# A change to a kernel

A Trainium2 kernel in raw Bass. Each change is traced through the code before it is run; then its result is given, and at the end why.

## The inputs

From the reference program:

~~~python
D_MODEL = 1024
BATCH = 1
SEQ = 512
DEPTH = 2
N_MIXERS = 4
HEAD_DIM = 64
ROPE_THETA = 500000.0
ROT_DIM = HEAD_DIM // 4
Q_BLOCK = 128
A_HEADS = 16
A_KV_HEADS = 4
A_WINDOW = 128
B_HEADS = 16
B_Q_RANK = 384
B_KV_RANK = 256
B_NOPE = 64
B_ROPE = 32
B_V = 64
C_HEADS = 16
C_KV_HEADS = 4
C_CMP_LEN = 32
C_CMP_STRIDE = 16
C_CMP_HIDDEN = 128
C_SEL_LEN = 64
C_N_SEL = 16
C_WINDOW = 512
D_HEADS = 8
D_SUB = 64
M_GROUPS = 4
M_PER_GROUP = 8
M_EXPERTS = M_GROUPS * M_PER_GROUP
M_TOPK = 2
M_HIDDEN = 512
LN_EPS = 1e-5
RMS_EPS = 1e-6
D_MIX = D_MODEL
N_GROUPS = 4
GROUP_WIDTH = D_MIX // N_GROUPS
N_HEADS_GROUP = GROUP_WIDTH // HEAD_DIM
CONF_KERNEL = 31
SHORT_KERNEL = 3
FFN_KERNEL = 3
D_FF = 2816
BLOCK_Q = 128
RET_CHUNK = 128
ROPE_BASE = 10000.0
NORM_EPS = 1e-6
N_IN_SLICES = 12
D_IN = N_IN_SLICES * GROUP_WIDTH
_drawn_inputs = setup_inputs
def setup_inputs(seed=0):
    out = dict(first_inputs(seed))
    for name, value in second_inputs(seed + 1).items():
        if name != "x":
            out[name + "_2"] = value
    return out
def setup_inputs(seed=0):
    import zlib
    import numpy as np
    out = dict(_drawn_inputs(seed))
    spreads = {}
    factors = {'b_q_norm': 7.01, 'b_kv_norm': 3.987, 'conf_dw_b_2': 2.848, 'conf_ln_b_2': 5.999}
    for name, (base, spread) in spreads.items():
        noise = np.random.default_rng([zlib.crc32(name.encode()), seed]).standard_normal(out[name].shape)
        drawn = base * np.exp(spread * noise) if base else spread * noise
        out[name] = jnp.asarray(drawn.astype(out[name].dtype))
    for name, factor in factors.items():
        out[name] = (out[name] * factor).astype(out[name].dtype)
    return out
~~~

## The kernel

This version passes the check below. Parts that the changes do not touch are left out, as marked.

~~~python
import math
from contextlib import ExitStack
import numpy as np
import concourse.bass as bass
from concourse import mybir
F32, BF16, I32, U32 = mybir.dt.float32, mybir.dt.bfloat16, mybir.dt.int32, mybir.dt.uint32
F32R = mybir.dt.float32r
ALU = mybir.AluOpType
ACT = mybir.ActivationFunctionType
AX = mybir.AxisListType
P = 128
SEQ = 512
D = 1024
NT = SEQ // P
ND = D // P
HD = 64
# ... lines 17 to 24 left out
SLOTS = 64
BELOW, WHOLE_PART = 63.0 / 128.0, 1.5 * 2.0 ** 23
MAX_BLOCKS = EXPERTS + SEQ * TOPK // SLOTS
COLS = MAX_BLOCKS + 2
MORE_COLS = COLS - (EXPERTS - 1)
# ... lines 30 to 32 left out
NO_ROW = 4096
# ... lines 34 to 44 left out
C_ICOL = C_I32 + 32
C_ISLOT = C_ICOL + COLS
C_TOK = C_ISLOT + P
C_HALF = C_TOK + NT
C_MASKA = C_HALF + 1
C_MASKS = C_MASKA + 2 * P
C_END = C_MASKS + P
# ... lines 52 to 66 left out
def constants():
# ... lines 68 to 73 left out
    c[:, C_BLK:C_BLK + P] = (i[:, None] // HD == i[None, :] // HD) / float(HD)
# ... lines 75 to 78 left out
    c[:, C_ICOL:C_ICOL + COLS] = np.arange(COLS)
    c[:, C_ISLOT:C_ISLOT + P] = i % SLOTS
    c[:, C_TOK:C_TOK + NT] = i[:, None] + P * np.arange(NT)
    c[:, C_HALF] = NO_ROW + i // SLOTS
# ... lines 83 to 117 left out
class Core:
    def __init__(self, nc, a, out):
        self.nc, self.a, self.out, self.stale = nc, a, out, []
        self.resid = nc.alloc_sbuf_tensor("resid", [P, NT, D], F32)
        self.cst = nc.alloc_sbuf_tensor("cst", [P, C_END], F32)
# ... lines 123 to 125 left out
        self.rankb = nc.alloc_sbuf_tensor("rankb", [P, 2, P], BF16)
        self.ps = nc.alloc_psum_tensor("ps", [P, 8, 512], F32)
    def attention_buffers(self, st):
        self.hT, self.ring = st.sb("hT", [P, ND, SEQ]), st.sb("ring", [P, 6, 2048])
# ... lines 130 to 133 left out
    @property
    def early(self):
        return self.hT[:, :, :].rearrange("p (n a) s -> p n (a s)", n=2)
    def sweep(self, loads, work, products):
        sems = [s for st in self.stale for s in st.sems]
        half = -(-len(sems) // 2)
        with self.nc.Block(no_gpsimd_drain=True) as block:
            @block.sync
            def _(sp):
                loads(sp)
            @block.scalar
            def _(act):
                work(act)
            @block.tensor
            def _(pe):
                products(pe)
            @block.gpsimd
            def _(pool):
                for s in sems[:half]:
                    pool.sem_clear(s)
            @block.vector
            def _(dve):
                for s in sems[half:]:
                    dve.sem_clear(s)
        self.free_stale()
    def free_stale(self):
        for st in self.stale:
            st.sem_ctx.close()
        self.stale = []
    def run_on(self, pe, n):
        for _ in range(n):
            pe.matmul(self.ps[:, 6, :], self.ident, self.cst[:, 0:512], start=True, stop=True)
    def const(self, at, n=P):
        return self.cst[:, at:at + n]
    @property
    def ident(self):
        return self.const(C_ID)
def rope_tile(k, dve, link, raw, rot, tables, tmp, rotated):
    link(dve.tensor_tensor(tmp[:, 0, :], raw, tables[:, 0, :], ALU.mult))
    dve.wait_ge(*rotated)
    link(dve.tensor_tensor(tmp[:, 1, :], rot, tables[:, 1, :], ALU.mult))
class Split:
    def __init__(self, st, name, shape):
        self.hi, self.lo = st.sb(name + "_hi", shape, F32R), st.sb(name + "_lo", shape, F32R)
def split_matmul(pe, out, stationary, moving, first, last):
    pe.matmul(out, stationary[0], moving[0], start=first, stop=False)
    pe.matmul(out, stationary[0], moving[1], start=False, stop=False)
    return pe.matmul(out, stationary[1], moving[0], start=False, stop=last)
class Plan:
    def __init__(self, k, name, at):
        self.nc, self.name, self.at = k.nc, name, at
    def put(self, name, kb, shape, dt=F32):
        end = int(kb * 1024) + math.prod(shape[1:]) * (2 if dt == BF16 else 4)
        assert int(kb * 1024) % 32 == 0 and self.at + end <= self.nc.sbuf_usable_end, (name, self.at + end)
        return self.nc.alloc_sbuf_tensor_at(f"{self.name}_{name}", shape, dt, offset=self.at + int(kb * 1024))
    def split(self, name, hi_kb, lo_kb, shape):
        return self.put(name + "_hi", hi_kb, shape, F32R), self.put(name + "_lo", lo_kb, shape, F32R)
    def row(self, kb, tensors):
        out, at = [], int(kb * 1024)
        for name, shape, dt in tensors:
            out.append(self.put(name, at / 1024, shape, dt))
            at += -(-math.prod(shape[1:]) * (2 if dt == BF16 else 4) // 32) * 32
        return out
# ... lines 197 to 204 stand in the diff
        self.xs = plan.put("xs", xs_kb, [SLOTS, D])
        f, u, b = F32, U32, BF16
        self.w, = plan.row(first_kb, [("rw", [P, ND, NL], f)])
        (self.gl, self.gm, self.gi, self.ge, self.gs, self.gw, self.gf, self.ohg, self.picked, self.el, self.em, self.ei,
         self.ratio, self.den, self.ef, self.oh, self.oht, self.nb, self.ends, self.rank_f, self.blk_f, self.slot_f, self.base_f, self.val,
         self.tok, self.exp_f) = plan.row(then_kb, [
            ("gl", [P, NT, 8], f), ("gm", [P, NT, 8], f), ("gi", [P, NT, 8], u),
            ("ge", [P, NT, GROUPS], f), ("gs", [P, NT], f), ("gw", [P, NT], f), ("gf", [P, NT], f), ("ohg", [P, NT, GROUPS], f),
            ("picked", [P, NT, PER_GROUP, GROUPS], f), ("el", [P, NT, PER_GROUP], f), ("em", [P, NT, 8], f), ("ei", [P, NT, 8], u),
# ... lines 214 to 248 stand in the diff
        act.wait_ge(self.shifted, 1)
        act.activation(self.ge[:, :, :], self.ge[:, :, :], ACT.Exp).then_inc(self.expd, 1)
        act.wait_ge(self.ratioed, 1)
        act.activation(self.ratio[:, :], self.ratio[:, :], ACT.Exp).then_inc(self.expd, 1)
    def choose(self, k, dve, link, r):
        x = self
        lg = k.ps[:, 0, :].rearrange("p (t c) -> p t c", t=NT)
        link(dve.memset(x.gl[:, :, :], NEG))
        link(dve.memset(x.start[:, 0:1], float(EXPERTS)))
        dve.wait_ge(x.made, NT)
        link(dve.tensor_copy(x.gl[:, :, 0:GROUPS], lg[:, :, 0:GROUPS]))
        link(each(dve.max(x.gm[:, t, :], x.gl[:, t, :]) for t in range(NT)))
        link(each(dve.max_index(x.gi[:, t, :], x.gm[:, t, :], x.gl[:, t, :]) for t in range(NT)))
        dve.tensor_tensor(x.ge[:, :, :], x.gl[:, :, 0:GROUPS], x.gm[:, :, 0:1].to_broadcast([P, NT, GROUPS]), ALU.subtract).then_inc(x.shifted, 1)
        link(dve.tensor_copy(x.gf[:, :], x.gi[:, :, 0]))
        link(dve.tensor_tensor(x.ohg[:, :, :], k.cst[:, C_I32:C_I32 + GROUPS].unsqueeze(1).to_broadcast([P, NT, GROUPS]),
                               x.gf[:, :].unsqueeze(2).to_broadcast([P, NT, GROUPS]), ALU.is_equal))
        link(each(dve.tensor_tensor(x.picked[:, t], lg[:, t, GROUPS:NL].rearrange("p (g e) -> p e g", g=GROUPS),
                                    x.ohg[:, t, :].unsqueeze(1).to_broadcast([P, PER_GROUP, GROUPS]), ALU.mult) for t in range(NT)))
        link(dve.tensor_reduce(x.el[:, :, :], x.picked[:, :, :, :], AX.X, ALU.add))
        link(each(dve.max(x.em[:, t, :], x.el[:, t, :]) for t in range(NT)))
        link(each(dve.max_index(x.ei[:, t, :], x.em[:, t, :], x.el[:, t, :]) for t in range(NT)))
        dve.tensor_tensor(x.ratio[:, :], x.em[:, :, 1], x.em[:, :, 0], ALU.subtract).then_inc(x.ratioed, 1)
        link(dve.tensor_copy(x.ef[:, :, :], x.ei[:, :, 0:TOPK].rearrange("p t c -> p c t")))
        link(dve.scalar_tensor_tensor(x.ef[:, :, :], x.gf[:, :].unsqueeze(1).to_broadcast([P, TOPK, NT]), float(PER_GROUP), x.ef[:, :, :], ALU.mult, ALU.add))
        link(dve.tensor_tensor(x.oht[:, :, :], k.const(C_I32, 32).unsqueeze(1).to_broadcast([P, 8, EXPERTS]),
                               x.ef[:, :, :].rearrange("p c t -> p (c t)").unsqueeze(2).to_broadcast([P, 8, EXPERTS]), ALU.is_equal))
        dve.tensor_copy(x.oh[:, :, :], x.oht[:, :, :]).then_inc(x.chosen, 1)
        link(each(dve.tensor_scalar(x.tok[:, 4 * c:4 * c + 4], k.const(C_TOK, NT), k.cst[:, C_TOK:C_TOK + 1], float(-NO_ROW), ALU.subtract, ALU.add)
                  for c in range(TOPK)))
        link(each(dve.tensor_scalar(x.val[:, 4 * c:4 * c + 4], x.tok[:, 4 * c:4 * c + 4], 2.0, float(NO_ROW + 2 * SEQ * c), ALU.mult, ALU.add)
                  for c in range(TOPK)))
    def lay(self, k, dve, link, r):
        x = self
        dve.wait_ge(x.ranked, 1)
        link(dve.tensor_scalar(x.nb[:, :], k.ps[:, 2, 0:32], 1.0 / SLOTS, -1.0 / SLOTS - BELOW, ALU.mult, ALU.add))
        link(dve.tensor_scalar(x.nb[:, :], x.nb[:, :], WHOLE_PART, -WHOLE_PART, ALU.add, ALU.add))
# ... lines 286 to 291 stand in the diff
        link(dve.tensor_reduce(x.base_f[:, :], big, AX.X, ALU.add))
        link(dve.tensor_scalar(x.blk_f[:, :], x.rank_f[:, :], 1.0 / SLOTS, -BELOW, ALU.mult, ALU.add))
        link(dve.tensor_scalar(x.blk_f[:, :], x.blk_f[:, :], WHOLE_PART, -WHOLE_PART, ALU.add, ALU.add))
        link(dve.scalar_tensor_tensor(x.slot_f[:, :], x.blk_f[:, :], -float(SLOTS), x.rank_f[:, :], ALU.mult, ALU.add))
# ... lines 296 to 319 stand in the diff
        link(dve.tensor_tensor(r.weight[:, 0, :], x.gw[:, :], x.den[:, :], ALU.mult))
        link(dve.tensor_tensor(r.weight[:, 1, :], r.weight[:, 0, :], x.ratio[:, :], ALU.mult))
        dve.wait_ge(x.done, 3)
    def first_rows(self, pool, normed, r):
        pool.wait_ge(normed, NT)
        pool.memset(self.xs[:, :], 0.0).then_inc(self.emptied, 1)
        pool.wait_ge(self.emptied, 1)
        pool.wait_ge(self.x_out, 16 * NT)
        pool.wait_ge(self.done, 1)
        pool.indirect_dma_start(out=self.xs[:, :], out_offset=None, in_=r.x_dram,
                                in_offset=bass.IndirectOffsetOnAxis(ap=r.take[0:SLOTS, 0:1], axis=0),
                                bounds_check=SEQ - 1, oob_is_err=False).then_inc(r.rows_in, 16)
    def list_experts(self, k, dve, link, r, listed):
        x = self
        link(dve.tensor_tensor(x.le[:, :, :], x.end[0:1, :].unsqueeze(1).to_broadcast([1, MORE_COLS, EXPERTS]),
                               k.cst[0:1, C_ICOL + EXPERTS - 1:C_ICOL + COLS].unsqueeze(2).to_broadcast([1, MORE_COLS, EXPERTS]), ALU.is_le))
        link(dve.tensor_reduce(x.exp_f[:, :], x.le[:, :, :], AX.X, ALU.add))
        link(dve.tensor_copy(r.expert[:, EXPERTS - 1:], x.exp_f[:, :]))
        dve.tensor_copy(r.expert[:, EXPERTS - 1:EXPERTS], k.cst[0:1, C_ICOL + EXPERTS - 1:C_ICOL + EXPERTS]).then_inc(listed, 1)
def own(k, pe, t):
    for half in range(2):
        pe.matmul(k.ps[:, 2 * t + half, :], k.ident, k.resid[:, t, half * 512:(half + 1) * 512], start=True, stop=False)
class AfterMix:
    def __init__(self, st, plan, name, gain_kb, small_kb):
        self.gain, self.shift = plan.put(name + "gain", gain_kb, [P, D]), plan.put(name + "shift", gain_kb + 4, [P, D])
        self.stats, self.mv, self.lnv, self.rs, self.eps = plan.row(small_kb, [
            (name + n, shape, F32) for n, shape in (("stats", [P, NT, 2, 6]), ("mv", [P, NT, 2]), ("lnv", [P, NT]), ("rs", [P, NT]), ("eps", [P, 1]))])
        (self.gain_in, self.out_made, self.evacuated, self.counted, self.var_ready, self.logged, self.rooted, self.gained, self.normed) = (
            st.sem(name + n) for n in ("gain_in", "out_made", "evacuated", "counted", "var_ready", "logged", "rooted", "gained", "normed_x"))
    def load_gains(self, k, sp, layer, n):
        sp.dma_start(self.gain[:, :], k.a["ln_g"][layer, n:n + 1, :].to_broadcast([P, D])).then_inc(self.gain_in, 16)
        sp.dma_start(self.shift[:, :], k.a["ln_b"][layer, n:n + 1, :].to_broadcast([P, D])).then_inc(self.gain_in, 16)
    def add(self, k, dve, t, half, bank):
        n = 2 * t + half
        part = k.resid[:, t, half * 512:(half + 1) * 512]
        dve.wait_ge(self.out_made, n + 1)
        dve.scalar_tensor_tensor(part, part, ALPHA, k.ps[:, bank, :], ALU.mult, ALU.add).then_inc(self.evacuated, 1)
        dve.wait_ge(self.evacuated, n + 1)
        dve.bn_stats(self.stats[:, t, half, :], part).then_inc(self.counted, 1)
        if half:
            dve.wait_ge(self.counted, n + 1)
            dve.bn_aggr(self.mv[:, t, :], self.stats[:, t, :, :]).then_inc(self.var_ready, 1)
    def stats_of_sum(self, k, dve, t):
        for half in range(2):
            dve.bn_stats(self.stats[:, t, half, :], k.ps[:, 2 * t + half, :]).then_inc(self.counted, 1)
        dve.wait_ge(self.counted, 2 * t + 2)
        dve.bn_aggr(self.mv[:, t, :], self.stats[:, t, :, :]).then_inc(self.var_ready, 1)
    def root(self, act, t):
        act.wait_ge(self.var_ready, t + 1)
        act.activation(self.lnv[:, t:t + 1], self.mv[:, t, 1:2], ACT.Ln, bias=self.eps[:, 0:1]).then_inc(self.logged, 1)
        act.wait_ge(self.logged, t + 1)
        act.activation(self.rs[:, t:t + 1], self.lnv[:, t:t + 1], ACT.Exp, scale=-0.5).then_inc(self.rooted, 1)
    def norm(self, k, dve, t):
        self.centre(k, dve, t, k.resid[:, t, :])
        self.finish(k, dve, t)
    def centre(self, k, dve, t, src):
        if t == 0:
            dve.wait_ge(self.gain_in, 32)
        dve.wait_ge(self.var_ready, t + 1)
        dve.scalar_tensor_tensor(k.resid[:, t, :], src, self.mv[:, t, 0:1], self.gain[:, :], ALU.subtract, ALU.mult).then_inc(self.gained, 1)
    def finish(self, k, dve, t):
        x = k.resid[:, t, :]
        dve.wait_ge(self.rooted, t + 1)
        dve.wait_ge(self.gained, t + 1)
        dve.scalar_tensor_tensor(x, x, self.rs[:, t:t + 1], self.shift[:, :], ALU.mult, ALU.add).then_inc(self.normed, 1)
# ... lines 385 to 391 stand in the diff
                ins.then_inc(rt.turned, 1)
class Collect:
    def __init__(self, st, plan, rows_kb, diag_kb, before):
        self.before = before
        self.rows = [plan.put(f"rows{t}", kb, [P, TOPK, D]) for t, kb in enumerate(rows_kb)]
        self.diag = plan.put("diag", diag_kb, [P, TOPK, NT, P])
        self.y_in = [st.sem(f"y{t}") for t in range(NT)]
        self.spread, self.collected = st.sem("spread"), st.sem("collected")
    def load(self, sp, t):
        src = self.before.y_dram.rearrange("(c t p h) d -> t p c (h d)", c=TOPK, p=P, h=2)[t]
        sp.dma_start(self.rows[t][:, :, :], src).then_inc(self.y_in[t], 16)
    def diagonals(self, k, act):
        for t in range(NT):
            for c in range(TOPK):
                ins = act.activation(self.diag[:, c, t, :], k.ident, ACT.Copy, scale=self.before.weight[:, c, t:t + 1])
        ins.then_inc(self.spread, 1)
    def add(self, k, pe, t):
        pe.wait_ge(self.spread, 1)
        pe.wait_ge(self.y_in[t], 16)
        for half in range(2):
            for c in range(TOPK):
                ins = pe.matmul(k.ps[:, 2 * t + half, :], self.diag[:, c, t, :], self.rows[t][:, c, half * 512:(half + 1) * 512], start=False, stop=c == TOPK - 1)
# ... lines 414 to 420 stand in the diff
def window_layer(k, base, layer, r, weights):
    st = Stage(k.nc, "win")
    plan = Plan(k, "win", base)
    x = plan.split("x", 0, 16, [P, ND, SEQ])
    ring = [plan.split(f"w{n}", 32 + 16 * n, 40 + 16 * n, [P, 2048]) for n in range(3)]
    second_out = plan.split("w_o2", 16, 24, [P, 2048])
    raw = plan.put("raw", 80, [P, 2, 2048])
    o = plan.split("o", 96, 112, [P, ND, SEQ])
    qT, kT, v = plan.put("q", 128, [P, ND, SEQ]), plan.put("k", 144, [P, 2, SEQ]), plan.put("v", 148, [P, NT, GW])
    probs, probsT = plan.put("probs", 152, [P, 2, 4, 2 * P]), plan.put("probsT", 160, [P, 2, 4 * P])
    bare, tmp, tables = plan.put("bare", 164, [P, 2, SEQ]), plan.put("tmp", 168, [P, 2, SEQ]), plan.put("tables", 172, [P, 2, SEQ])
    am = AfterMix(st, plan, "m", 164, 181)
    rt = Routing(st, plan, k.hT, 160, 164, 172, 168, 178.5, 174.375)
    sinks, mx, nm, sm, es, rd = plan.row(181.5, [("sinks", [P, A_HEADS], F32)] + [(n, [P, 2, 4], F32) for n in ("mx", "nm", "sm", "es", "rd")])
    (ident_in, cst_in, tab_in, sink_in, cast, x_turned, x_hi, x_lo, hi_made, lo_made, proj, v_kept, bare_kept, rotated, placed, scored, maxed,
     expd, normed, turned, turned_kept, mixed, o_hi, o_lo, cleared, half_hi, half_lo, chain) = (st.sem(n) for n in (
        "ident_in", "cst_in", "tab_in", "sink_in", "cast", "x_turned", "x_hi", "x_lo", "hi_made", "lo_made", "proj", "v_kept", "bare_kept",
        "rotated", "placed", "scored", "maxed", "expd", "normed", "turned", "turned_kept", "mixed", "o_hi", "o_lo", "cleared", "half_hi", "half_lo", "chain"))
    x_in, loaded = [st.sem(f"x{t}") for t in range(NT)], [st.sem(f"loaded{n}") for n in range(2)]
    a = k.a
    K, V, Q, O = 0, 1, 2, 6
    pieces = [ring[p % 3] for p in range(6)] + [ring[0], ring[1], second_out, ring[2]]
    view = lambda p, pattern, **kw: [y[:, :].rearrange(pattern, **kw) for y in pieces[p]]
    laid = lambda p, y: y.rearrange("p (x g d) -> p g x d", g=2, d=HD) if Q <= p < O else y
    as_read = lambda p: raw[:, p % 2, :].rearrange("p (g x d) -> p g x d", g=2, d=HD) if Q <= p < O else raw[:, p % 2, :]
    tile_banks = lambda t: k.ps[:, 2 * t:2 * t + 2, :].rearrange("p b c -> p (b c)")
    by_column = lambda t: tile_banks(t).rearrange("p (j c) -> p j c", j=ND)
    cols = lambda t: slice(t * P, (t + 1) * P)
    units = WIN_UNITS
    width = lambda n: P if n == 0 else 2 * P
    pair = lambda u: 0 if u < 6 else 2 * ((u + 1) % 2)
    heads = lambda u: k.ps[:, pair(u):pair(u) + 2, :].rearrange("p b (i w) -> p (b i) w", i=2)
    tile_of = lambda u, i: 4 * units[u][1] + 2 * units[u][2] + i
    out_bank = lambda t, half: {(2, 1): 2, (3, 0): 3}.get((t, half), 7)
    bare_unit = lambda q: (0, 1, 7, 2, 7, 2, 7, 2, 7, 2)[q]
    with k.nc.Block(no_gpsimd_drain=True) as block:
        @block.sync
        def _(sp):
            def load(p):
                if p >= 2:
                    sp.wait_ge(lo_made, p - 1)
                dst = raw[:, p % 2, :]
                if p < Q:
                    sp.dma_start(dst.rearrange("p (j c) -> p j c", j=ND),
                                 a["a_w_in"][0, :, 1024 + p * GW:1024 + (p + 1) * GW].rearrange("(j p) c -> p j c", p=P)).then_inc(loaded[p % 2], 16)
                elif p < O:
                    gp, half = (p - Q) // 2, (p - Q) % 2
                    for g in range(2):
                        at = HD * (8 * gp + 4 * g + 2 * half)
                        sp.dma_start(dst.rearrange("p (g j c) -> p g j c", g=2, j=ND)[:, g],
                                     a["a_w_in"][0, :, at:at + 2 * HD].rearrange("(j p) c -> p j c", p=P)).then_inc(loaded[p % 2], 16)
                else:
                    gp, half = (p - O) // 2, (p - O) % 2
                    for g in range(2):
                        row = HD * (8 * gp + 4 * g + 2 * half)
                        sp.dma_start(raw[HD * g:HD * g + HD, p % 2, :].rearrange("d (i n) -> d i n", i=2),
                                     a["a_w_o"][0, row:row + 2 * HD, :].rearrange("(i d) n -> d i n", i=2)).then_inc(loaded[p % 2], 16)
            def x_tile(t):
                sp.dma_start(k.resid[:, t, :], a["x"][0, t * P:(t + 1) * P, :]).then_inc(x_in[t], 16)
            def keep_rows(t):
                sp.wait_ge(am.normed, t + 1)
                sp.dma_start(r.x_dram[t * P:(t + 1) * P, :], k.resid[:, t, :]).then_inc(rt.x_out, 16)
            sp.dma_start(k.cst[:, 0:P], a["k_cst"][:, 0:P]).then_inc(ident_in, 16)
# ... lines 484 to 489 left out
            sp.dma_start(k.cst[:, P:], a["k_cst"][:, P:]).then_inc(cst_in, 16)
            sp.dma_start(tables[:, :, :], a["k_ropea"]).then_inc(tab_in, 16)
            sp.dma_start(sinks[:, :], a["a_sinks"][0:1, :].to_broadcast([P, A_HEADS])).then_inc(sink_in, 16)
# ... lines 493 to 511 left out
            sp.wait_ge(rt.x_out, 16 * NT)
# ... lines 513 to 518 left out
        def _(pe):
# ... lines 520 to 524 left out
            def key_tile(i, part):
                hi, lo = view(K, "p (j c) -> p j c", j=ND)
                for j in range(ND):
                    if j == ND // 2:
                        pe.wait_ge(lo_made, K + 1)
                    ins = split_matmul(pe, k.ps[:, i, part], [y[:, j, i * P:(i + 1) * P] for y in (hi, lo)], [y[:, j, part] for y in x], j == 0, j == ND - 1)
# ... lines 531 to 536 left out
            def query_tile(m, part):
                if m % 2 == 0 and part == 0:
                    pe.wait_ge(lo_made, Q + m // 2 + 1)
                if part == 0 and m >= 2:
# ... lines 541 to 543 left out
                for j in range(4 * part, 4 * part + 4):
                    ins = split_matmul(pe, k.ps[:, bare_unit(2 + m), :], [y[:, j, i, :] for y in (hi, lo)], [y[:, j, :] for y in x],
                                       j == 0, j == ND - 1)
                if part:
                    ins.then_inc(proj, 1)
            def rotate(q):
# ... lines 550 to 552 left out
                pe.matmul(k.ps[:, 6 if q < 2 else 3, :], k.const(C_RA), bare[:, q % 2, :], start=True, stop=True).then_inc(rotated, 1)
            def scores(u):
# ... lines 555 to 557 left out
                if u >= 7:
                    pe.wait_ge(expd, u - 1)
                elif u and u < 6:
                    pe.wait_ge(expd, u)
                for g in range(2):
                    pe.matmul(k.ps[:, pair(u) + g, :].rearrange("p (i c) -> p i c", i=2)[:, :, 0:w], k.identb[:, :],
                              k.maskab[:, 2 * P - w:2 * P].unsqueeze(1).to_broadcast([P, 2, w]), start=True, stop=False)
# ... lines 565 to 570 left out
            def turn(u):
# ... lines 572 to 580 left out
                ins.then_inc(turned, 1)
# ... lines 582 to 686 left out
            rt.logits(k, pe, 0)
            out_part(3, 2)
            out_part(3, 3)
            rt.logits(k, pe, 1)
            am.turn(k, pe, rt, 2)
            rt.logits(k, pe, 2)
            am.turn(k, pe, rt, 3)
            rt.logits(k, pe, 3)
            rt.rank_and_list(k, pe)
        @block.scalar
        def _(act):
# ... lines 698 to 700 left out
            def high(p):
# ... lines 702 to 705 left out
                act.activation(laid(p, pieces[p][0][:, :]), as_read(p), ACT.Copy).then_inc(hi_made, 1)
# ... lines 707 to 713 left out
            def exps(u):
# ... lines 715 to 717 left out
                if u >= 2:
                    act.wait_ge(turned, u - 1)
# ... lines 720 to 723 left out
                ins.then_inc(expd, 1)
            def keep_turned(u):
                nk = width(units[u][0]) // P
                act.wait_ge(turned, u + 1)
# ... lines 728 to 794 left out
            copy = lambda dst, src: act.activation(dst, src, ACT.Copy)
            for t in range(2):
                for half in range(2):
                    take_turned(k, copy, act, rt, t, half)
            am.root(act, 2)
            for half in range(2):
                take_turned(k, copy, act, rt, 2, half)
            am.root(act, 3)
            take_turned(k, copy, act, rt, 3, 0)
            rt.exps(act)
        @block.vector
        def _(dve):
# ... lines 807 to 810 left out
            def low(p):
                dve.wait_ge(hi_made, p + 1)
                hi, lo = pieces[p]
                dve.tensor_tensor(laid(p, lo[:, :]), as_read(p), laid(p, hi[:, :].bitcast(F32)), ALU.subtract).then_inc(lo_made, 1)
# ... lines 815 to 830 left out
            def norms(u):
                w, b = width(units[u][0]), u % 2
                dve.wait_ge(expd, u + 1)
# ... lines 834 to 855 left out
            dve.tensor_copy(k.maskab[:, :], k.const(C_MASKA, 2 * P)).then_inc(cast, 1)
            dve.tensor_copy(k.masksb[:, :], k.const(C_MASKS)).then_inc(cast, 1)
            dve.tensor_copy(k.rankb[:, 0, :], k.const(C_TRIRANK)).then_inc(cast, 1)
            dve.tensor_copy(k.rankb[:, 1, :], k.const(C_ONE)).then_inc(cast, 1)
# ... lines 860 to 923 left out
class Routes:
    def __init__(self, nc, name):
        self.weight = nc.alloc_sbuf_tensor(f"{name}_weight", [P, TOPK, NT], F32)
        self.take = nc.alloc_sbuf_tensor(f"{name}_take", [P, COLS], I32)
        self.put = nc.alloc_sbuf_tensor(f"{name}_put", [P, COLS], I32)
        self.expert = nc.alloc_sbuf_tensor(f"{name}_expert", [1, COLS], I32)
# ... lines 930 to 944 left out
    def load(self, sp, layer, s, e, before, chunks=range(6)):
# ... lines 946 to 975 left out
def experts(k, layer, r, rt, weights, early, held):
    st = Stage(k.nc, f"moe{layer}")
    xs, xsT = rt.xs, st.sb("xsT", [P, ND, SLOTS])
    silu, hid, hidT, ys = st.sb("silu", [P, 256]), st.sb("hid", [P, 256]), st.sb("hidT", [P, 2, P]), st.sb("ys", [P, 512])
    take, put = st.sb("take", [SLOTS, 1], I32), st.sb("put", [P, 1], I32)
    (take_set, put_set, rows_turned, xsT_kept, silued, hid_kept, hid_turned, hidT_kept, ys_kept, tick_sp, tick_pool, tick_pe, chain, expert_set, grown) = (
        st.sem(n) for n in ("take_set", "put_set", "rows_turned", "xsT_kept", "silued", "hid_kept", "hid_turned", "hidT_kept",
# ... lines 983 to 988 left out
    with k.nc.Block(no_gpsimd_drain=True) as block:
# ... lines 990 to 1014 left out
        def _(pool):
            def gather(b):
                pool.tensor_copy(take[:, :], r.take[0:SLOTS, bass.ds(b, 1)]).then_inc(take_set, 1)
                wait_then_tick(pool, take_set, b, tick_pool)
                pool.indirect_dma_start(out=xs[:, :], out_offset=None, in_=r.x_dram,
                                        in_offset=bass.IndirectOffsetOnAxis(ap=take[:, 0:1], axis=0),
                                        bounds_check=SEQ - 1, oob_is_err=False).then_inc(rows_in, 16)
            n = pool.value_load(r.blocks[0:1, 0:1], **count)
            pool.wait_ge(rows_turned, 1)
            gather(1)
            def body(s, times, b):
                wait_then_tick(pool, rows_turned, b + 2, tick_pool)
# ... lines 1027 to 1037 left out
        def _(pe):
            def turn_rows():
                for j in range(ND):
                    ins = pe.transpose(k.ps[:, 0, j * SLOTS:(j + 1) * SLOTS], row_of_tile[:, j // 4, j % 4, :], k.cst[0:SLOTS, C_ID:C_ID + SLOTS])
                ins.then_inc(rows_turned, 1)
# ... lines 1043 to 1112 left out
        def _(dve):
# ... lines 1114 to 1117 left out
            dve.wait_ge(rows_turned, 1)
# ... lines 1119 to 1123 left out
            def body(s, times, b):
# ... lines 1125 to 1129 left out
                dve.wait_ge(rows_turned, b + 2)
# ... lines 1131 to 1138 left out
def latent_layer(k, base, layer, before, r, weights):
    st = Stage(k.nc, "lat")
    plan = Plan(k, "lat", base)
# ... lines 1142 to 1156 left out
    hT = plan.put("hT", 96, [P, ND, SEQ])
    cm = AfterMix(st, plan, "c", 170, 180.75)
    am = AfterMix(st, plan, "m", 170, 181.25)
    rt = Routing(st, plan, hT, 160, 164, 172, 168, 178.5, 174.375)
    gains, nm, sm, rd, rms_eps = plan.row(180.25, [("gains", [P, 5], F32), ("nm", [P, 4], F32), ("sm", [P, 4], F32), ("rd", [P, 4], F32), ("rms_eps", [P, 1], F32)])
    (tab_in, small_in, fresh, cleared, hi_made, lo_made, x_turned, x_hi, x_lo, down, c_kept, squared, summed, logged, rooted, scaled, c_hi, c_lo,
     up, bare_kept, rotated, placed, kr_made, q_kept, k_kept, v_kept, scored, maxed, expd, normed, turned, turned_kept, mixed, o_hi, o_lo, chain) = (
        st.sem(n) for n in (
            "tab_in", "small_in", "fresh", "cleared", "hi_made", "lo_made", "x_turned", "x_hi", "x_lo", "down", "c_kept", "squared", "summed",
            "logged", "rooted", "scaled", "c_hi", "c_lo", "up", "bare_kept", "rotated", "placed", "kr_made", "q_kept", "k_kept", "v_kept", "scored",
            "maxed", "expd", "normed", "turned", "turned_kept", "mixed", "o_hi", "o_lo", "chain"))
    loaded = [st.sem(f"loaded{n}") for n in range(2)]
    a = k.a
    DOWN, UQ, UKV, O = 0, 3, 6, 8
# ... lines 1171 to 1207 left out
    with k.nc.Block(no_gpsimd_drain=True) as block:
        @block.sync
        def _(sp):
# ... lines 1211 to 1225 left out
            def keep_rows(t):
                sp.wait_ge(am.normed, t + 1)
                sp.dma_start(r.x_dram[t * P:(t + 1) * P, :], k.resid[:, t, :]).then_inc(rt.x_out, 16)
# ... lines 1229 to 1259 left out
            sp.wait_ge(rt.made, NT)
            weights.load(sp, layer, 1, 1, lambda c: None, range(4, 5))
            sp.wait_ge(rt.x_out, 16 * NT)
# ... lines 1263 to 1273 left out
        def _(pe):
# ... lines 1275 to 1279 left out
            def down_tile(m, part):
# ... lines 1281 to 1284 left out
                for j in range(ND):
                    ins = split_matmul(pe, k.ps[0:down_rows(m), m, part], [y[:, j, at:at + down_rows(m)] for y in (hi, lo)], [y[:, j, part] for y in x],
                                       j == 0, j == ND - 1)
                return ins
            def add_squares(m):
                pe.wait_ge(squared, m + 1)
                lat = 0 if m < 3 else 1
                pe.matmul(k.ps[:, 6 + lat, :], k.const(C_ONE), sq[:, :], start=m in (0, 3), stop=m in (2, 4)).then_inc(summed, 1)
# ... lines 1293 to 1315 left out
            def rotate(m):
# ... lines 1317 to 1319 left out
                pe.matmul(k.ps[:, 6 + m % 2, :], k.const(C_RB), bare[:, m % 2, :], start=True, stop=True).then_inc(rotated, 1)
            def scores(u):
# ... lines 1322 to 1329 left out
                else:
                    pe.wait_ge(expd, u)
# ... lines 1332 to 1340 left out
            def turn(u, second):
                n, g = units[u]
                done = turns_to(u) + second
                pe.wait_ge(normed, u + 1)
                if done:
                    pe.wait_ge(turned_kept, done)
# ... lines 1347 to 1349 left out
                ins.then_inc(turned, 1)
# ... lines 1351 to 1416 left out
            pe.matmul(k.ps[0:B_ROPE, 6, :], k.cst[0:B_ROPE, C_RB:C_RB + B_ROPE], c_raw[0:B_ROPE, 5, :], start=True, stop=True).then_inc(rotated, 1)
# ... lines 1418 to 1440 left out
            rt.logits(k, pe, 0)
            for e in range(4, 8):
                out_part(3, e)
            rt.logits(k, pe, 1)
            am.turn(k, pe, rt, 2)
            rt.logits(k, pe, 2)
            am.turn(k, pe, rt, 3)
            rt.logits(k, pe, 3)
            rt.rank_and_list(k, pe)
        @block.scalar
        def _(act):
# ... lines 1452 to 1507 left out
            def exps(u):
                w = (units[u][0] + 1) * P
                act.wait_ge(maxed, u + 1)
                if u:
                    act.wait_ge(turned, turns_to(u))
                for i in range(4):
                    ins = act.activation(probs[:, i, 0:w], k.ps[:, i, 0:w], ACT.Exp, bias=nm[:, i:i + 1], scale=scale, accum_out=sm[:, i:i + 1])
                ins.then_inc(expd, 1)
            def keep_turned(u):
                n = units[u][0]
                for second in range(2 if n >= 2 else 1):
                    nk = min(2, n + 1 - 2 * second)
                    act.wait_ge(turned, turns_to(u) + second + 1)
# ... lines 1521 to 1585 left out
            copy = lambda dst, src: act.activation(dst, src, ACT.Copy)
            for half in range(2):
                take_turned(k, copy, act, rt, 0, half)
            for half in range(2):
                take_turned(k, copy, act, rt, 1, half)
            am.root(act, 2)
            for half in range(2):
                take_turned(k, copy, act, rt, 2, half)
            am.root(act, 3)
            take_turned(k, copy, act, rt, 3, 0)
            rt.exps(act)
        @block.vector
        def _(dve):
# ... lines 1599 to 1634 left out
            def maxes(u):
                w = (units[u][0] + 1) * P
                dve.wait_ge(scored, u + 1)
                if u:
                    dve.wait_ge(expd, u)
                link(dve.tensor_reduce(nm[:, :], k.ps[:, 0:4, 0:w], AX.X, ALU.max))
                dve.tensor_scalar(nm[:, :], nm[:, :], -scale, None, ALU.mult).then_inc(maxed, 1)
            def norms(u):
                w = (units[u][0] + 1) * P
                dve.wait_ge(expd, u + 1)
# ... lines 1645 to 1729 left out
CHUNKS, CHUNK_WIDE = ((0,), (1,), (2, 3)), (512, 384, 384)
TRI_BANKS = ((4, 5, 2), (3, 4, 5))
wide = lambda kt: SEQ - kt * P
class Rounds:
    def __init__(self, st, name, mix, norm):
        self.mix, self.norm = mix, norm
        self.squared, self.rooted, self.added, self.scaled, self.turned, self.h_hi, self.h_lo = (
            st.sem(f"{name}_{n}") for n in ("squared", "rooted", "added", "scaled", "turned", "h_hi", "h_lo"))
# ... lines 1738 to 1752 left out
def second_block(k, before):
# ... lines 1754 to 1758 left out
    plan = Plan(k, "l", k.nc.sbuf_base)
# ... lines 1760 to 1828 left out
    with k.nc.Block() as block:
        @block.sync
        def _(sp):
# ... lines 1832 to 1837 left out
            def broadcast(dst, name, l, sem):
                sp.dma_start(dst[:, :], a[name][l:l + 1, :].to_broadcast([P, D])).then_inc(sem, 16)
# ... lines 1840 to 1897 left out
        def _(pe):
            def turn(g, t):
# ... lines 1900 to 1902 left out
                ins.then_inc(g.turned, 1)
# ... lines 1904 to 1923 left out
            def in_halves(l, g, one, piece, made, turns=((), (), (3,), ())):
# ... lines 1925 to 1932 left out
                for q in range(4):
                    one(q, slice(2 * P, SEQ)).then_inc(made, 1)
            def mixer(l):
# ... lines 1936 to 1945 left out
                def pair_scores(tile, c, keys, queries, masked, made):
                    for kt in CHUNKS[c]:
                        at = TRI_AT[kt] - TRI_AT[CHUNKS[c][0]]
                        banks = [k.ps[:, 2 + 2 * (c % 2) + half, :] for half in range(2)]
                        for half in range(2):
# ... lines 1951 to 1953 left out
                            if not masked:
                                ins.then_inc(made, 1)
                        if masked:
                            for half in range(2):
                                ins = pe.matmul(banks[half][:, at:at + P], k.identb[:, :], k.masksb[:, :], start=False, stop=True)
                                if kt == CHUNKS[c][-1]:
                                    ins.then_inc(made, 1)
# ... lines 1961 to 1970 left out
                def tri(hd):
                    pe.wait_ge(x.sp_done, hd + 1)
                    for c in range(3):
# ... lines 1974 to 1976 left out
                        for kt in CHUNKS[c]:
# ... lines 1978 to 1981 left out
                            ins = pe.matmul(k.ps[:, TRI_BANKS[hd % 2][c], o:o + wide(kt)], k.const(C_TRISB), ln[:, TRI_AT[kt]:TRI_AT[kt] + wide(kt)],
                                            start=True, stop=not later)
                            for lead, part in later:
                                if kt == 0 and lead == 2:
                                    pe.wait_ge(later_summed, 3 * (SB_HEADS * l + hd) + 3)
                                ins = pe.matmul(k.ps[:, TRI_BANKS[hd % 2][c], o + lead * P:o + lead * P + part.shape[-1]], k.const(C_ONE), part,
# ... lines 1988 to 2002 left out
                def spin(m):
# ... lines 2004 to 2007 left out
                    pe.matmul(k.ps[:, 7, :], k.const(C_RR), src, start=True, stop=True).then_inc(x.spun, 1)
# ... lines 2009 to 2068 left out
                for i in range(2):
                    ins = pe.matmul(work(0, SEQ), k.const(C_ONE), gate[:, i, :], start=i == 0, stop=i == 1)
# ... lines 2071 to 2073 left out
                for i in range(2):
                    pe.matmul(work(1 + i, SEQ), k.const(C_BLK), ro[:, i, :], start=True, stop=True).then_inc(x.stat, 1)
                pe.wait_ge(x.squares, 2)
                for i in range(2):
                    ins = pe.matmul(work(3, SEQ), k.const(C_ONE), conf_sq[:, i, :], start=i == 0, stop=i == 1)
# ... lines 2079 to 2081 left out
                for i in range(2):
                    pe.matmul(work(i, SEQ), k.const(C_BLK), ret_sq[:, i, :], start=True, stop=True).then_inc(x.stat, 1)
# ... lines 2084 to 2158 left out
            def turn_parameters():
                pe.wait_ge(rows_in, DEPTH * 11 * 16)
                for l in range(DEPTH):
                    for s in range(3):
                        ins = pe.transpose(k.ps[:, 6 + l, s * P:s * P + n_par[s]], rows[0:n_par[s], l, s, :], k.cst[0:n_par[s], C_ID:C_ID + n_par[s]])
# ... lines 2164 to 2178 left out
        def _(act):
# ... lines 2180 to 2219 left out
            def finish(g, t, made):
                junk, r = xn_of(g)[t % 2], index_of(g)
                if t >= 2:
                    act.wait_ge(g.turned if g.norm else g.added, t - 1)
                if g.mix:
                    act.wait_ge(made, t + 1)
# ... lines 2226 to 2231 left out
            def split_high(g, t):
                act.wait_ge(g.turned, t + 1)
                act.activation(tile_cols(h.hi, t), by_column(t), ACT.Copy).then_inc(g.h_hi, 1)
            def finish_all(g, made):
                finish(g, 0, made)
                finish(g, 1, made)
                split_high(g, 0)
                finish(g, 2, made)
                split_high(g, 1)
                finish(g, 3, made)
# ... lines 2242 to 2425 left out
        def _(dve):
# ... lines 2427 to 2458 left out
            def mixer(l):
# ... lines 2460 to 2474 left out
                def subtract(hd):
                    for c in range(3):
                        at = TRI_AT[CHUNKS[c][0]]
                        part = z[hd % 2][:, at:at + CHUNK_WIDE[c]]
                        dve.wait_ge(x.tri_made, 3 * hd + c + 1)
                        dve.tensor_tensor(part, part, k.ps[:, TRI_BANKS[hd % 2][c], 0:CHUNK_WIDE[c]], ALU.subtract).then_inc(x.subbed, 1)
# ... lines 2481 to 2662 left out
    rt = window_layer(k, base, 0, routes[0], weights)
    experts(k, 0, routes[0], rt, weights, lambda n: down_piece(k, n), held_first)
    rt = latent_layer(k, base, 1, routes[0], routes[1], weights)
# ... lines 2666 to 2685 left out
~~~

## The check

Each version is built for the chip and then run in the instruction-level simulator with its race detector on. The run must end, and the outputs must be finite and agree with the reference within bounds. A version can fail by a data race, a semaphore race, a deadlock, NaN or inf, wrong values, a read of memory that it has not written, or a refusal by the build. The simulator fills memory that was never written with NaN and refuses most reads of bytes that still belong to an earlier tile. The race detector takes semaphore waits and drains, with what follows from them, as order. Queue order serves between TensorE's matmuls and transposes, except in the row-tile case below; on another engine it does not order a compute instruction's write after an earlier compute instruction's read, whatever the distance. It also counts as data races, when nothing orders them, two engines on one PSUM bank and 32-partition quadrant, reads included; two matmuls from different row tiles of one tiling mode into one bank and quadrant; and two Pool instructions in which different Q7 cores both read or both write the same 16 partitions, the cores being counted from each operand's start partition. A wait on an engine's compute instruction covers its earlier compute instructions. Most reads of SBUF or PSUM bytes last written under another tensor's name are refused, padding included.

## Change 1, to the kernel above

~~~diff
--- before.py
+++ after.py
@@ -197,8 +197,8 @@
 class Routing:
     def __init__(self, st, plan, hT, in_blk_kb, in_slot_kb, le_kb, xs_kb, first_kb, then_kb):
         self.hT = hT
-        self.in_blk = plan.put("in_blk", in_blk_kb, [P, 8, 4, COLS], BF16)
-        self.in_slot = plan.put("in_slot", in_slot_kb, [P, 8, P], BF16)
+        self.in_blk = plan.put("in_blk", in_blk_kb, [P, 8, 5, COLS], BF16)
+        self.in_slot = plan.put("in_slot", in_slot_kb, [P, 8, SLOTS], BF16)
         self.big = plan.put("big", in_slot_kb + 2, [P, 8, EXPERTS])
         self.near = plan.put("near", in_slot_kb + 3, [P, COLS])
         self.le = plan.put("le", le_kb, [1, MORE_COLS, EXPERTS])
@@ -214,35 +214,40 @@
             ("ratio", [P, NT], f), ("den", [P, NT], f), ("ef", [P, TOPK, NT], f), ("oh", [P, 8, EXPERTS], b), ("oht", [P, 8, EXPERTS], f),
             ("nb", [P, EXPERTS], f), ("ends", [P, 1 + EXPERTS], f), ("rank_f", [P, 8], f), ("blk_f", [P, 8], f), ("slot_f", [P, 8], f), ("base_f", [P, 8], f), ("val", [P, 8], f), ("tok", [P, 8], f), ("exp_f", [1, MORE_COLS], f)])
         self.start, self.end = self.ends[:, 0:EXPERTS], self.ends[:, 1:1 + EXPERTS]
-        (self.w_in, self.x_out, self.turned, self.taken, self.made, self.shifted, self.ratioed, self.expd, self.chosen, self.ranked, self.laid,
+        (self.w_in, self.x_out, self.turned, taken_first, taken_second, self.made, self.shifted, self.ratioed, self.expd, self.chosen, self.ranked, self.laid,
          self.listed, self.done, self.emptied, self.near_kept) = (st.sem(n) for n in (
-            "rw_in", "x_out", "rows_turned", "rows_taken", "logits", "gshifted", "ratioed", "gexpd", "chosen", "ranked", "laid", "listed", "done", "emptied", "near_kept"))
+            "rw_in", "x_out", "rows_turned", "rows_taken_first", "rows_taken_second", "logits", "gshifted", "ratioed", "gexpd", "chosen", "ranked", "laid", "listed", "done", "emptied", "near_kept"))
+        self.taken = (taken_first, taken_second)
     def load_router(self, k, sp, layer):
         for g, n, m in (("moe_w_group", 0, GROUPS), ("moe_w_expert", GROUPS, EXPERTS)):
             sp.dma_start(self.w[:, :, n:n + m], k.a[g][layer].rearrange("(j p) c -> p j c", p=P)).then_inc(self.w_in, 16)
     def logits(self, k, pe, t):
-        pe.wait_ge(self.taken, 2 * t + 2)
         if t == 0:
             pe.wait_ge(self.w_in, 32)
         for j in range(ND):
+            if j % 4 == 0:
+                pe.wait_ge(self.taken[j // 4], t + 1)
             ins = pe.matmul(k.ps[:, 0, t * P:t * P + NL], self.hT[:, j, t * P:(t + 1) * P], self.w[:, j, :], start=j == 0, stop=j == ND - 1)
         ins.then_inc(self.made, 1)
     def rank_and_list(self, k, pe):
         pe.wait_ge(self.chosen, 1)
         for a in range(8):
+            ins = pe.matmul(k.ps[:, 2, 0:32], k.rankb[:, 1, :], self.oh[:, a, :], start=a == 0, stop=a == 7)
+        ins.then_inc(self.ranked, 1)
+        for a in range(8):
             for b in range(a):
                 pe.matmul(k.ps[:, 1, a * 32:(a + 1) * 32], k.rankb[:, 1, :], self.oh[:, b, :], start=b == 0, stop=False)
-            pe.matmul(k.ps[:, 1, a * 32:(a + 1) * 32], k.rankb[:, 0, :], self.oh[:, a, :], start=a == 0, stop=True)
-        for a in range(8):
-            ins = pe.matmul(k.ps[:, 2, 0:32], k.rankb[:, 1, :], self.oh[:, a, :], start=a == 0, stop=a == 7)
+            ins = pe.matmul(k.ps[:, 1, a * 32:(a + 1) * 32], k.rankb[:, 0, :], self.oh[:, a, :], start=a == 0, stop=True)
         ins.then_inc(self.ranked, 1)
         pe.wait_ge(self.laid, 1)
         for a in range(8):
-            ins = pe.matmul(k.ps[:, 3, 0:2 * COLS], self.in_slot[:, a, :], self.in_blk[:, a, 0:2, :].rearrange("p a b -> p (a b)"), start=a == 0, stop=a == 7)
+            ins = pe.matmul(k.ps[0:SLOTS, 3, 0:2 * COLS], self.in_slot[:, a, :], self.in_blk[:, a, 0:2, :].rearrange("p a b -> p (a b)"), start=a == 0, stop=a == 7)
         ins.then_inc(self.listed, 1)
         pe.wait_ge(self.laid, 2)
-        for a in range(8):
-            ins = pe.matmul(k.ps[:, 7, 0:COLS], self.in_slot[:, a, :], self.in_blk[:, a, 2, :], start=a == 0, stop=a == 7)
+        for h in range(2):
+            for a in range(8):
+                ins = pe.matmul(k.ps[SLOTS * h:SLOTS * h + SLOTS, 7, 0:2 * COLS], self.in_slot[:, a, :], self.in_blk[:, a, 2:4, :].rearrange("p a b -> p (a b)"),
+                                start=a == 0, stop=a == 7)
         ins.then_inc(self.listed, 1)
         k.run_on(pe, 3)
     def exps(self, act):
@@ -286,6 +291,7 @@
         link(dve.tensor_scalar(x.nb[:, :], x.nb[:, :], 0.0, None, ALU.max))
         link(dve.tensor_tensor_scan(x.end, k.const(C_ONE, 32), x.nb[:, :], float(EXPERTS), ALU.mult, ALU.add))
         big = x.big[:, :, :]
+        dve.wait_ge(x.ranked, 2)
         link(dve.tensor_tensor(big, k.ps[:, 1, 0:256].rearrange("p (a e) -> p a e", a=8), x.oht[:, :, :], ALU.mult))
         link(dve.tensor_reduce(x.rank_f[:, :], big, AX.X, ALU.add))
         link(dve.tensor_tensor(big, x.oht[:, :, :], x.start.unsqueeze(1).to_broadcast([P, 8, EXPERTS]), ALU.mult))
@@ -296,24 +302,26 @@
         link(dve.scalar_tensor_tensor(x.base_f[:, :], x.blk_f[:, :], -1.0, x.base_f[:, :], ALU.add, ALU.add))
         link(dve.scalar_tensor_tensor(x.blk_f[:, :], x.blk_f[:, :], float(SLOTS), x.ef[:, :, :].rearrange("p c t -> p (c t)"), ALU.mult, ALU.add))
         link(dve.tensor_tensor(x.blk_f[:, :], x.blk_f[:, :], x.base_f[:, :], ALU.min))
-        link(dve.tensor_tensor(x.in_slot[:, :, :], k.const(C_ISLOT).unsqueeze(1).to_broadcast([P, 8, P]),
-                               x.slot_f[:, :].unsqueeze(2).to_broadcast([P, 8, P]), ALU.is_equal))
-        part, hot = lambda n: x.in_blk[:, :, n, :], x.in_blk[:, :, 3, :]
+        link(dve.tensor_tensor(x.in_slot[:, :, :], k.const(C_ISLOT, SLOTS).unsqueeze(1).to_broadcast([P, 8, SLOTS]),
+                               x.slot_f[:, :].unsqueeze(2).to_broadcast([P, 8, SLOTS]), ALU.is_equal))
+        part, hot = lambda n: x.in_blk[:, :, n, :], x.in_blk[:, :, 4, :]
         over = lambda y: y[:, :].unsqueeze(2).to_broadcast([P, 8, COLS])
         link(dve.tensor_tensor(hot, k.const(C_ICOL, COLS).unsqueeze(1).to_broadcast([P, 8, COLS]), over(x.blk_f), ALU.is_equal))
         dve.tensor_scalar(part(0), hot, k.cst[:, C_TOK:C_TOK + 1], None, ALU.mult)
         dve.tensor_tensor(part(1), hot, over(x.tok), ALU.mult).then_inc(x.laid, 1)
-        dve.tensor_tensor(part(2), hot, over(x.val), ALU.mult).then_inc(x.laid, 1)
+        dve.tensor_tensor(part(2), hot, over(x.val), ALU.mult)
+        dve.tensor_scalar(part(3), hot, k.cst[:, C_TOK:C_TOK + 1], 2.0, ALU.mult, ALU.mult).then_inc(x.laid, 1)
         dve.wait_ge(x.expd, 2)
         link(dve.tensor_reduce(x.gs[:, :], x.ge[:, :, :], AX.X, ALU.add))
         dve.wait_ge(x.listed, 1)
-        dve.tensor_copy(x.near[:, :], k.ps[:, 3, 0:COLS]).then_inc(x.near_kept, 1)
+        dve.tensor_copy(x.near[0:SLOTS, :], k.ps[0:SLOTS, 3, 0:COLS]).then_inc(x.near_kept, 1)
         dve.wait_ge(x.near_kept, 1)
-        dve.scalar_tensor_tensor(r.take[:, :], k.ps[:, 3, COLS:2 * COLS], float(NO_ROW), x.near[:, :], ALU.add, ALU.add).then_inc(x.done, 1)
+        dve.scalar_tensor_tensor(r.take[0:SLOTS, :], k.ps[0:SLOTS, 3, COLS:2 * COLS], float(NO_ROW), x.near[0:SLOTS, :], ALU.add, ALU.add).then_inc(x.done, 1)
         dve.tensor_scalar(r.blocks[:, :], x.end[0:1, EXPERTS - 1:EXPERTS], float(1 - EXPERTS), None, ALU.add).then_inc(x.done, 1)
+        dve.wait_ge(x.done, 2)
         dve.wait_ge(x.listed, 2)
-        link(dve.scalar_tensor_tensor(x.near[:, :], x.near[:, :], 2.0, k.ps[:, 7, 0:COLS], ALU.mult, ALU.add))
-        dve.tensor_scalar(r.put[:, :], x.near[:, :], k.cst[:, C_HALF:C_HALF + 1], None, ALU.add).then_inc(x.done, 1)
+        link(dve.tensor_scalar(x.near[:, :], k.ps[:, 7, 0:COLS], k.cst[:, C_HALF:C_HALF + 1], None, ALU.add))
+        dve.tensor_tensor(r.put[:, :], x.near[:, :], k.ps[:, 7, COLS:2 * COLS], ALU.add).then_inc(x.done, 1)
         link(dve.reciprocal(x.gw[:, :], x.gs[:, :]))
         link(dve.tensor_scalar(x.den[:, :], x.ratio[:, :], 1.0, None, ALU.add))
         link(dve.reciprocal(x.den[:, :], x.den[:, :]))
@@ -385,7 +393,8 @@
     def turn(self, k, pe, rt, t):
         pe.wait_ge(self.normed, t + 1)
         if t:
-            pe.wait_ge(rt.taken, 2 * t)
+            pe.wait_ge(rt.taken[0], t)
+            pe.wait_ge(rt.taken[1], t)
         for j in range(ND):
             ins = pe.transpose(k.ps[:, 4 + j // 4, (j % 4) * P:(j % 4 + 1) * P], k.resid[:, t, j * P:(j + 1) * P], k.ident)
             if j % 4 == 3:
@@ -414,7 +423,7 @@
         ins.then_inc(self.collected, 1)
 def take_turned(k, copy, eng, rt, t, half):
     eng.wait_ge(rt.turned, 2 * t + half + 1)
-    copy(rt.hT[:, 4 * half:4 * half + 4, t * P:(t + 1) * P], k.ps[:, 4 + half, :].rearrange("p (j c) -> p j c", j=4)).then_inc(rt.taken, 1)
+    copy(rt.hT[:, 4 * half:4 * half + 4, t * P:(t + 1) * P], k.ps[:, 4 + half, :].rearrange("p (j c) -> p j c", j=4)).then_inc(rt.taken[half], 1)
 WIN_UNITS = [(0, 0, 0), (1, 0, 0), (0, 0, 1), (1, 0, 1), (0, 1, 0), (1, 1, 0), (0, 1, 1), (1, 1, 1),
              (2, 0, 0), (2, 0, 1), (2, 1, 0), (2, 1, 1), (3, 0, 0), (3, 0, 1), (3, 1, 0), (3, 1, 1)]
 WIN_DONE = [max(u for u, (n, _, _) in enumerate(WIN_UNITS) if n == t) + 1 for t in range(NT)]
~~~

### Trace

**Step 1. Hunks in order.**
- `in_blk` grows from 4 to 5 planes of COLS. `in_slot` shrinks from 128 to SLOTS columns.
- Semaphore `taken` becomes two semaphores, indexed by half.
- `logits` waits per half, at j = 0 and j = 4.
- `rank_and_list` does the bank 2 count first and increments `ranked` twice. The bank 3 product covers partitions 0:64. The bank 7 product runs twice (h = 0, 1) over two planes.
- `lay` gains `wait_ge(x.ranked, 2)`.
- `in_slot`, `hot` (plane 4), `part(3)` and the `laid` increment change. `near` and `take` are limited to 64 rows. A wait on `done` 2 is added. `put` has new arithmetic.
- `turn` waits on both `taken` semaphores, and `take_turned` increments `rt.taken[half]`.

**Step 2. Space.** MAX_BLOCKS = 32 + 1024/64 = 48, so COLS = 50. `in_blk` takes 8·5·50·2 = 4000 bytes from 160 KB, and `in_slot` starts at 164 KB, which is 4096 bytes later. The two do not touch. `in_slot` takes 1024 bytes, `big` follows at +2 KB (1024 bytes) and `near` at +3 KB (200 bytes). In the window plan the added bytes lie under `probsT` (160 to 164 KB), whose last use precedes routing. What the latent plan has at 160 KB is left out. All five planes are written under the new name before they are read: `hot`, then parts 0 to 3.

**Step 3. Semaphore names.** The unpacking has w_in, x_out, turned, two taken, made, shifted, ratioed, expd, chosen, ranked, laid, listed, done, emptied and near_kept: 16 targets. The string tuple also has 16, in the same order. One more semaphore is live per stage. The total in use cannot be formed from the printed lines, but the growth is one.

**Step 4. Can the split `taken` hang or be met by the wrong increment?** ACT calls `take_turned` for (0,0), (0,1), (1,0), (1,1), (2,0), (2,1), (3,0). The call for (3,1) is not on ACT, so it lies in left-out DVE lines. `taken[0]` gets 4 increments, all from ACT. `taken[1]` gets 3 from ACT and then the one for tile 3.
- First trip: `logits(0)` needs `taken[0]` ≥ 1, then `taken[1]` ≥ 1 at j = 4.
- Middle: `turn(2)` needs both ≥ 2 before banks 4 and 5 are overwritten, and `logits(2)` needs 3 and 3.
- Last: `turn(3)` needs 3 and 3. The (3,1) copy waits for `turned` ≥ 8, which comes only from `turn(3)`, so it cannot fill the count of 3 early. `logits(3)` needs 4 and 4.

Each half-read of `hT` (j 0..3 or 4..7) is covered by the increment of its own copy. No cycle appears.

**Step 5. Does starting `logits` before the second half is taken expose bank 0?** For t ≥ 1 only PE writes there before `made` reaches 4, and DVE reads after `dve.wait_ge(x.made, NT)`. For t = 0, earlier DVE readers of bank 0 precede `normed`, on which `turn` waits. ACT's earlier work precedes its first copy, which `taken[0]` covers. The wait in mid-group leaves the group open in bank 0 while ACT reads bank 5, a different bank.

**Step 6. Early `ranked`.** PE accumulates bank 2 with a = 0..7 and increments to 1. DVE then reads `k.ps[:, 2, 0:32]` while PE writes bank 1. The banks differ, so there is no collision. Bank 1 is first read in `big`, directly after `dve.wait_ge(x.ranked, 2)`, and that increment sits on the final matmul of a = 7. In each 32-column slice the group opens with start at b = 0, or at the closing matmul for a = 0. Starting the next slice clears bits only of slices already complete. `ins` is bound by the closing matmul. The reading is safe.

**Step 7. `in_slot` values.** `C_ISLOT` holds i % 64, so its first 64 columns are 0..63. The stationary operand is [128, 64], so the output has 64 partitions. For bank 3, `ps[0:64, 3, 0:100]` matches the 2·50 moving columns.

**Step 8. Bank 7 in two halves.** h = 0 writes partitions 0:64 and h = 1 writes 64:128, both with K = 128 and therefore one row tile. Does the second start destroy the first half? The Trainium skill's PSUM page states that `first_mm` clears the bank's bits, not its data, and only in the 32-partition quadrants written: quadrants 2 and 3 for h = 1. The first half stays, and it is finished anyway. Output start 64 with 64 columns is a legal column position. The `listed` increment is on the last matmul of h = 1, and matmuls complete in order, so `listed` ≥ 2 covers both halves.

**Step 9. `laid`.** `laid` = 1 follows parts 0 and 1, and PE reads planes 0:2 while DVE writes planes 2 and 3: disjoint bytes. `part(2)` lost its increment, but `part(3)` follows on DVE with `laid` = 2, and a wait on an engine's compute instruction covers its earlier compute instructions. Both read `hot`, which `link` closed.

**Step 10. Values in bf16.** `tok` = 128t − 4096, a multiple of 128 with a factor up to 32: exact. `val` = 2·tok + 4096 + 1024c = 256t − 4096 + 1024c: exact. `part(3)` = 2i ≤ 254, even: exact. The old `put` was 2·near + val-sum + C_HALF. The new one is (val-sum + C_HALF) + sum of 2i. For a filled slot both give 256t + 1024c + 2i + p//64. For an empty slot both give 4096 + p//64. Row p holds slot p % 64 in both halves, as the duplicated columns gave before.

**Step 11. `near` and `take`.** The copy writes `near[0:64]`, and `near_kept` orders the reader that makes `take`. The next write of `near` covers all 128 rows. Could it run over that read? `dve.wait_ge(x.done, 2)` is new and covers the `take` instruction at `done` = 1. The overwrite is linked before the `put` add reads it. The third `done` increment still comes from `put`, so `wait_ge(x.done, 3)` can be met. Pool's `done` ≥ 1 still follows `take`.

**Step 12. Unwritten rows.** `r.take[64:128]` and bank 3 partitions 64:128 are no longer written. The printed readers are `r.take[0:SLOTS, 0:1]` in `first_rows` and `r.take[0:SLOTS, bass.ds(b, 1)]` in `gather`; both stay inside 0:64. `put` reads all 128 rows of `near` and of bank 7 columns 50:100, all written.

**Step 13. Operands.** The `put` add has one PSUM input and one SBUF input. `part(3)` takes a pointer scalar and an immediate. Every DVE operand starts at partition 0. `run_on` writes bank 6 while DVE reads bank 7, so those accesses are apart.

**Step 14. Weighing.** No fault was found. The riskiest new access is the full-height overwrite of `near` after the `take` read, closed by `dve.wait_ge(x.done, 2)`. Next is the bank 1 read, closed by the wait on `ranked` 2. What remains is in left-out lines: other users of `taken`, and the latent plan at 160 KB. The forecast is that the version passes.

Verdict before the run: it passes the check (chance of passing: 91 in 100).

### Result

The version passed the check. It also gave the right result on a Trainium2 chip.

## Why change 1 passed

A near version failed with a semaphore race:

~~~text
SemaphoreRace: PE (I-1279) waits for semaphore $156 win_rows_taken >= 7, which can be met by Activation (I-1656) (incremented it to 7) and also by DVE (I-2147) (incremented it to 8): on hardware the wait may pass after either.
~~~

From that version to this one (the hunks that bear on the fault; one other is left out):

~~~diff
--- before.py
+++ after.py
@@ -215,7 +215,8 @@
             ("nb", [P, EXPERTS], f), ("ends", [P, 1 + EXPERTS], f), ("rank_f", [P, 8], f), ("blk_f", [P, 8], f), ("slot_f", [P, 8], f), ("base_f", [P, 8], f), ("val", [P, 8], f), ("tok", [P, 8], f), ("exp_f", [1, MORE_COLS], f)])
         self.start, self.end = self.ends[:, 0:EXPERTS], self.ends[:, 1:1 + EXPERTS]
-        (self.w_in, self.x_out, self.turned, self.taken, self.made, self.shifted, self.ratioed, self.expd, self.chosen, self.ranked, self.laid,
+        (self.w_in, self.x_out, self.turned, taken_first, taken_second, self.made, self.shifted, self.ratioed, self.expd, self.chosen, self.ranked, self.laid,
          self.listed, self.done, self.emptied, self.near_kept) = (st.sem(n) for n in (
-            "rw_in", "x_out", "rows_turned", "rows_taken", "logits", "gshifted", "ratioed", "gexpd", "chosen", "ranked", "laid", "listed", "done", "emptied", "near_kept"))
+            "rw_in", "x_out", "rows_turned", "rows_taken_first", "rows_taken_second", "logits", "gshifted", "ratioed", "gexpd", "chosen", "ranked", "laid", "listed", "done", "emptied", "near_kept"))
+        self.taken = (taken_first, taken_second)
     def load_router(self, k, sp, layer):
         for g, n, m in (("moe_w_group", 0, GROUPS), ("moe_w_expert", GROUPS, EXPERTS)):
@@ -226,5 +227,5 @@
         for j in range(ND):
             if j % 4 == 0:
-                pe.wait_ge(self.taken, 2 * t + 1 + j // 4)
+                pe.wait_ge(self.taken[j // 4], t + 1)
             ins = pe.matmul(k.ps[:, 0, t * P:t * P + NL], self.hT[:, j, t * P:(t + 1) * P], self.w[:, j, :], start=j == 0, stop=j == ND - 1)
         ins.then_inc(self.made, 1)
@@ -392,5 +394,6 @@
         pe.wait_ge(self.normed, t + 1)
         if t:
-            pe.wait_ge(rt.taken, 2 * t)
+            pe.wait_ge(rt.taken[0], t)
+            pe.wait_ge(rt.taken[1], t)
         for j in range(ND):
             ins = pe.transpose(k.ps[:, 4 + j // 4, (j % 4) * P:(j % 4 + 1) * P], k.resid[:, t, j * P:(j + 1) * P], k.ident)
@@ -421,5 +424,5 @@
 def take_turned(k, copy, eng, rt, t, half):
     eng.wait_ge(rt.turned, 2 * t + half + 1)
-    copy(rt.hT[:, 4 * half:4 * half + 4, t * P:(t + 1) * P], k.ps[:, 4 + half, :].rearrange("p (j c) -> p j c", j=4)).then_inc(rt.taken, 1)
+    copy(rt.hT[:, 4 * half:4 * half + 4, t * P:(t + 1) * P], k.ps[:, 4 + half, :].rearrange("p (j c) -> p j c", j=4)).then_inc(rt.taken[half], 1)
 WIN_UNITS = [(0, 0, 0), (1, 0, 0), (0, 0, 1), (1, 0, 1), (0, 1, 0), (1, 1, 0), (0, 1, 1), (1, 1, 1),
              (2, 0, 0), (2, 0, 1), (2, 1, 0), (2, 1, 1), (3, 0, 0), (3, 0, 1), (3, 1, 0), (3, 1, 1)]
~~~

The easiest place to break was `logits` for t = 3. It now starts on half 0 of `hT` before half 1 is taken. ACT copies (3,0) with `take_turned(k, copy, act, rt, 3, 0)`. The message shows that DVE makes the other increment; its call is left out.

In the near version both copies raised one semaphore, and PE waited with `pe.wait_ge(self.taken, 2 * t + 1 + j // 4)`, which is 7 at t = 3, j = 0. ACT and DVE are not ordered with each other. DVE's increment can therefore make the 7 while the ACT copy of `hT[:, 0:4, 384:512]` is unfinished. The message names this: `win_rows_taken >= 7`, met by Activation or by DVE. The rule comes from the message: a wait that different increments can meet is a race when an increment it did not count is ordered neither after the wait nor after the increments it counted.

Here `pe.wait_ge(self.taken[j // 4], t + 1)` with `.then_inc(rt.taken[half], 1)` ties each wait to its own half. At t = 3 each count of 4 needs that half's fourth copy.

The kernel before the change was protected by `pe.wait_ge(self.taken, 2 * t + 2)`: 8 needs both copies. Its `turn` wait at t = 3 was 6, and six earlier ACT copies fill that.

The trace in hindsight. The forecast was right. Step 4 decided it: counts of 4 and 4, with each half-read "covered by the increment of its own copy". It did not spell out the race of the shared count at 7, and step 14 ranked the `near` overwrite as riskiest; the near version's message names `win_rows_taken` and says nothing of `near`. Steps 2 (last use of `probsT`, the latent plan at 160 KB), 4 (the DVE call for (3,1)), 5 (earlier users of bank 0), 9 and 11 (`link`) and 12 (unprinted readers of `take`) rested on left-out lines. The pass settles these and the semaphore total for the simulator and build, and the right chip result agrees. Whether `dve.wait_ge(x.done, 2)` was needed is not run by itself.

To carry over. When a wait for all copies is split into waits for single copies and two engines raise the same semaphore, check for each count which engine's increment can make it. Separate semaphores per part, as here, bind each wait to its own copy.
